# A change to a kernel

A Trainium2 kernel in Tile. Each change is traced through the code before it is run; then its result is given, and at the end why.

## The inputs

From the reference program:

~~~python
D_MODEL = 1024
BATCH = 1
SEQ = 512
DEPTH = 2
D_MIX = 2 * D_MODEL
GROUP_W = D_MIX // 4
CHUNK = 128
Q_BLOCK = 128
ROPE_THETA = 10000.0
EPS = 1e-6
NEG_INF = -1e30
RET_HEADS = 4
RET_DK = 64
RET_DV = GROUP_W // RET_HEADS
DIFF_HEADS = 4
DIFF_DK = 64
DIFF_DV = GROUP_W // DIFF_HEADS
SSD_HEAD_DIM = 64
SSD_HEADS = GROUP_W // SSD_HEAD_DIM
SSD_GROUPS = 2
SSD_STATE = 128
SSD_CONV = 4
SSD_XBC = GROUP_W + 2 * SSD_GROUPS * SSD_STATE
MLSTM_HEADS = 4
MLSTM_DH = GROUP_W // MLSTM_HEADS
MLSTM_CONV = 4
RET_COLS = 2 * RET_HEADS * RET_DK + 2 * GROUP_W
DIFF_COLS = 4 * GROUP_W
SSD_COLS = SSD_XBC + SSD_HEADS + GROUP_W
MLSTM_COLS = 2 * GROUP_W + GROUP_W + GROUP_W + 2 * MLSTM_HEADS + GROUP_W
IN_COLS = RET_COLS + DIFF_COLS + SSD_COLS + MLSTM_COLS
kernel_name = 'hymba_style_retention_diffattn_ssd_mlstm'
_first_inputs = setup_inputs
_narrow_inputs = setup_inputs
~~~

The reference program's inputs, by name, type and shape:

~~~text
x: float32 [1, 512, 1024]
norm_w: float32 [2, 1024]
w_in: float32 [2, 1024, 7696]
w_out: float32 [2, 2048, 1024]
diff_lambda: float32 [2, 4, 64]
diff_norm_w: float32 [2, 128]
ssd_conv_w: float32 [2, 4, 1024]
ssd_conv_b: float32 [2, 1024]
ssd_dt_bias: float32 [2, 8]
ssd_a_log: float32 [2, 8]
ssd_d: float32 [2, 8]
ssd_norm_w: float32 [2, 512]
mlstm_conv_w: float32 [2, 4, 1024]
mlstm_conv_b: float32 [2, 1024]
mlstm_gate_b: float32 [2, 8]
mlstm_norm_w: float32 [2, 512]
final_norm_w: float32 [1024]
~~~

## The kernel

This version passes the check below. Parts that the changes do not touch are left out, as marked.

~~~python
import math
import heapq
from contextlib import ExitStack
import numpy as np
import concourse.bass as bass
import concourse.tile as tile
from concourse import bass_utils, mybir
from concourse._compat import with_exitstack
F32 = mybir.dt.float32
F32R = mybir.dt.float32r
BF16 = mybir.dt.bfloat16
AF = mybir.ActivationFunctionType
ALU = mybir.AluOpType
AX = mybir.AxisListType
P = 128
S = 512
D = 1024
NT = S // P
KD = D // P
DEPTH = 2
GW = 512
EPS = 1e-6
NEG = -1e30
RQ, RV, RZ = 0, 512, 1024
DQ, DK, DV, DZ = 1536, 2048, 2560, 3072
XS, BC, DT, SZ = 3584, 4096, 4608, 4616
MQ, MK, MV, MO, MG, MZ = 5128, 5640, 6152, 6664, 7176, 7184
BLOCKS = [("mv", MV), ("mo", MO), ("mq", MQ), ("mk", MK), ("mz", MZ),
          ("dq", DQ), ("dk", DK), ("dv", DV), ("dz", DZ),
          ("xs", XS), ("bc", BC), ("sz", SZ),
          ("rqk", RQ), ("rv", RV), ("rz", RZ)]
BIDX = {n: i for i, (n, _) in enumerate(BLOCKS)}
GROUPS = {"r": 0, "d": 1, "s": 2, "m": 3}
R_DNW, R_SNW, R_MNW, R_GB, R_AL, R_SD, R_LAM = 0, 128, 640, 1152, 1168, 1176, 1184
R_W = 1184
ORDER = ["mv", "gates", "mq", "mk", "mlstm", "mo", "mz", "dk", "dq", "diff", "dv", "dz", "m", "xs", "bc", "ssd", "d",
         "rqk", "sz", "rv", "rz", "ret", "s", "r"]
QS = 4
W = {'norm': 9.0, 'g1': 1.5, 'g2': 7.3, 'g3': 1.8, 'g4': 10.4, 'mB': 1.8, 'mC': 1.3, 'mN': 5.0, 'mF': 9.6, 'sB': 10.2,
     'sN': 0.0, 'sF': 6.1, 'rC': 2.3, 'rN': 0.0, 'rF': 9.8, 'dT': 9.14, 'dN': 1.0, 'dM': 3.0, 'dV': 6.68, 'dF': 15.46,
     'm0': 5.3, 's0': 8.8, 'dT1': 0.6, 'dN1': 1.0, 'hp': 100, 'he': 100, 'hr': 50, 'hd': 50, 'dS': 4.7, 'dQ': 6.0,
     'ha': 50}
C_ID, C_TRI, C_TRIL, C_DEC, C_QW, C_KW, C_CC, C_SS, C_SG, C_CD = (
    0, 128, 256, 384, 896, 1152, 1156, 1668, 2180, 2196)
C_W = 2198
def _consts():
    c = np.zeros((P, C_W), np.float32)
    i = np.arange(P)
    c[:, C_ID:C_ID + P] = np.eye(P)
    c[:, C_TRI:C_TRI + P] = i[:, None] <= i[None, :]
    c[:, C_TRIL:C_TRIL + P] = np.where(i[:, None] >= i[None, :], 0.0, NEG)
    log_g = np.log(1.0 - np.exp2(-5.0 - np.arange(4)))
    rel = i[None, :] - i[:, None]
# ... lines 54 to 64 left out
    c[:, C_CC:C_CC + S] = np.tile(cos.T, (4, 1))
    c[:, C_SS:C_SS + S] = np.tile(np.concatenate([-sin.T, sin.T], 0), (2, 1))
# ... lines 67 to 69 left out
class Trunk:
    def __init__(self, ctx, tc, aps, dbg=None):
# ... lines 72 to 74 left out
        mk = lambda n, b, **k: ctx.enter_context(tc.tile_pool(name=n, bufs=b, **k))
        self.cp = mk("cp", 1)
        self.pool = mk("pool", 1)
        self.ps = mk("ps", 1, space=bass.MemoryType.PSUM)
        self.banks = [(0.0, b) for b in range(8)]
        self.bank = {}
        self.n = 0
        self.clk = 0.0
        self.heap = []
        self.done = set()
    def mm(self, out, lhsT, rhs, start=True, stop=True, share=1.0, **kw):
        n = 1
        for d in rhs.shape[1:]:
            n *= d
        self.clk += max(n, 64 if lhsT.dtype == F32 else 256) / 2400.0 * (4 if lhsT.dtype == F32 else 1) * share
        self.nc.tensor.matmul(out, lhsT=lhsT, rhs=rhs, start=start, stop=stop, **kw)
    def tr(self, out, src, ident=None):
        self.clk += 0.107
        self.nc.tensor.transpose(out, src, self.ident if ident is None else ident)
    def later(self, delay, fn):
        self.n += 1
        heapq.heappush(self.heap, (self.clk + delay, self.n, fn))
    def spawn(self, gen, delay=0.0):
        def step():
            for w in gen:
                self.later(w, step)
                return
        self.later(delay, step)
    def due(self):
        while self.heap and self.heap[0][0] <= self.clk:
            heapq.heappop(self.heap)[2]()
    def drive(self, filler):
        for w in filler:
            self.due()
            if w == "wait":
                assert self.heap
                t, _, fn = heapq.heappop(self.heap)
                self.clk = max(self.clk, t)
                fn()
        while self.heap:
            t, _, fn = heapq.heappop(self.heap)
            self.clk = max(self.clk, t)
            fn()
    def wait(self, key):
        while key not in self.done:
            yield "wait"
    def t(self, tag, shape, dt=F32, bufs=None):
        self.n += 1
        return self.pool.tile(shape, dt, tag=tag, name=f"{tag}_{self.n}", bufs=bufs)
    def pg(self):
        return self.t("w", [P, 512], bufs=7)
    def ev(self):
        return self.t("e", [P, 512], bufs=4)
    def sm(self, shape, dt=F32, tag=None, bufs=8):
        w = int(np.prod(shape[1:]))
        tag = tag or ("s4" if w <= 8 else "s64")
        return self.t(tag, shape, dt, bufs=bufs)
    def psum(self, tag="S"):
        self.n += 1
        _, b = heapq.heappop(self.banks)
        p = self.ps.tile([P, 512], F32, tag=f"b{b}", name=f"ps{tag}_{self.n}", bufs=1)
        self.bank[id(p)] = p, b
        return p
    def free(self, *ps):
        for p in ps:
            q, b = self.bank.pop(id(p))
            assert q is p
            heapq.heappush(self.banks, (self.clk, b))
    def setup(self):
        nc = self.nc
        self.h = [self.cp.tile([P, D], F32, name=f"h{t}") for t in range(NT)]
        for half in range(2):
            hs = slice(half * 512, (half + 1) * 512)
            nc.sync.dma_start(out=self.h[0][:, hs], in_=self.x[0:P, hs])
        self.load_nw(0, nc.sync)
        cst = self.cp.tile([P, C_W], F32, name="cst")
        nc.sync.dma_start(out=cst[:, 0:P], in_=self.cst[:, 0:P])
        self.rest = lambda: nc.sync.dma_start(out=cst[:, P:], in_=self.cst[:, P:])
        self.c = lambda o, w, p=P: cst[:p, o:o + w]
        self.ident = self.c(C_ID, P)
        self.ones = self.cp.tile([P, P], F32, name="ones")
        nc.vector.memset(self.ones, 1.0)
        p = self.psum()
        for _ in range(12):
            self.mm(p[:, 0:P], lhsT=self.ones, rhs=self.ones)
        self.free(p)
        self.nhalf = self.cp.tile([P, 8], F32, name="nhalf")
        nc.vector.memset(self.nhalf, -0.5)
        self.zrow = self.cp.tile([4, P], F32, name="zrow")
        nc.vector.memset(self.zrow, 0.0)
    def setup2(self):
        nc = self.nc
        self.cap = self.cp.tile([P, P], F32, name="cap")
        nc.vector.tensor_scalar(self.cap, self.c(C_TRI, P), 1.0, -NEG, ALU.subtract, ALU.mult)
        self.mlow = self.c(C_TRIL, P)
    def rsqrt(self, out, m, n):
        self.nc.gpsimd.tensor_tensor(out=out, in0=m, in1=self.nhalf[:, :n], op=ALU.pow)
    def bc(self, ap, n):
        return ap.unsqueeze(2).to_broadcast([ap.shape[0], ap.shape[1], n])
    def norm_stats(self, t, cuts=(0, 512, D)):
# ... lines 175 to 178 left out
        for i in range(n):
# ... lines 180 to 184 left out
            if i < n - 1:
                nc.vector.tensor_scalar(m, ms[:, i:i + 1], e, None, ALU.add)
                e = m
            else:
                nc.vector.tensor_scalar(m, ms[:, i:i + 1], e, 1.0 / D, ALU.add, ALU.mult)
        r = self.sm([P, 1])
        self.rsqrt(r, m, 1)
        return r
    def load_nw(self, l, eng):
        self.nw = [self.t("bcm", [P, 512], bufs=2) for _ in range(2)]
        for half in range(2):
            eng.dma_start(out=self.nw[half],
                          in_=self.nrm[l:l + 1, half * 512:(half + 1) * 512].to_broadcast([P, 512]))
    def params(self, l):
        nc = self.nc
        self.l = l
        if l:
            self.load_nw(l, nc.scalar)
        self.loads(l)
        self.spawn(self.params2(l), 12.0)
    def loads(self, l):
        nc = self.nc
        rows = self.t("rows", [P, R_W], bufs=1)
        nc.sync.dma_start(out=rows, in_=self.rows[l:l + 1, 0:R_W].to_broadcast([P, R_W]))
        lam = self.t("w", [P, 256], bufs=7)
        nc.sync.dma_start(out=lam, in_=self.rows[l:l + 1, R_LAM:R_LAM + 256].to_broadcast([P, 256]))
        cv = self.t("cv", [P, 2, 8, 5], bufs=2)
        nc.sync.dma_start(out=cv, in_=self.convp[l])
        self.prm = rows, lam, cv
# ... lines 214 to 236 left out
    def norm_in(self):
        self.uh = self.t("uh", [P, KD, S], F32R, bufs=1)
        self.ul = self.t("ul", [P, KD, S], F32R, bufs=1)
# ... lines 240 to 264 left out
    def split_half(self, raw, j, vector=False):
        nc = self.nc
        hi = self.t("whi", [P, 512], F32R, bufs=10)
        lo = self.t("wlo", [P, 512], F32R, bufs=10)
        with self.tc.high_priority(W["hp"]):
            (nc.vector.tensor_copy if vector else nc.scalar.copy)(out=hi, in_=raw)
            eng = nc.vector if j else nc.gpsimd
            eng.tensor_tensor(out=lo, in0=raw, in1=hi.bitcast(F32), op=ALU.subtract)
        return hi, lo
    def split_w(self, src, g):
        raw = self.t("raw", [P, 2, 512], bufs=2)
        self.nc.sync.dma_start(out=raw, in_=src)
        return [self.split_half(raw[:, j, :], 1) for j in range(2)]
    def load_block(self, name):
        b = BIDX[name]
        return [q for g in range(4) for q in self.split_w(self.win[self.l, b, :, 2 * g:2 * g + 2, :], g)]
    def start(self, evac):
        nc = self.nc
        E = mybir.EngineType
        b = BIDX["mv"]
        w = []
        def run(g, n=None):
            for i, _ in enumerate(g):
                if n and i == n - 1:
                    return
        with self.tc.manual_schedule(engines={E.Activation, E.DVE, E.Pool, E.SP}):
# ... lines 291 to 311 left out
            first = [(int(x[1]), ("hl".index(x[0]),)) for x in hl.split()]
            pr = [self.proj_tok("mv", evac, w, (t,), None if t else first) for t in range(NT)]
            run(n[0], 3)
            split(0, 1)
# ... lines 316 to 341 left out
    def steps_of(self, tiles, staggered):
        h = KD // 2 if staggered else KD
        for i, t in enumerate(tiles):
            if not i:
                yield from ((t, k) for k in range(h))
            for k in range(h, KD):
                yield t, k
                if i + 1 < len(tiles):
                    yield tiles[i + 1], k - h
            if not staggered and i + 1 < len(tiles):
                yield from ((tiles[i + 1], k) for k in range(KD))
    def proj_tok(self, name, evac, w=None, toks=range(NT), order=None):
        w = w or self.load_block(name)
        steps = [(t, k, parts) for t in toks for k, parts in order] if order else \
                [(t, k, (0, 1)) for t, k in self.steps_of(list(toks), name != "mv")]
        banks, n = {}, {}
        for t, k, parts in steps:
            if t not in banks:
                yield from self.wait(("u", self.l, t))
                banks[t] = self.psum("pj")
                n[t] = 0
            p = banks[t]
            ts_ = slice(t * P, (t + 1) * P)
            for part in parts:
                for u in (self.uh,) if part else (self.uh, self.ul):
                    n[t] += 1
                    self.mm(p, lhsT=u[:, k, ts_], rhs=w[k][part], start=(n[t] == 1), stop=(n[t] == 3 * KD))
            yield
            if n[t] == 3 * KD:
                evac(t, p)
                self.free(p)
                self.done.add((name, self.l, t))
    def proj_feat(self, name, evac):
        w = self.load_block(name)
        banks = {}
        for f, k in self.steps_of(range(4), True):
            p = banks[f] if k else banks.setdefault(f, self.psum("pj"))
            fs = slice(f * P, (f + 1) * P)
            hi, lo = w[k][0][:, fs], w[k][1][:, fs]
            self.mm(p, lhsT=hi, rhs=self.uh[:, k, :], start=(k == 0), stop=False)
            self.mm(p, lhsT=hi, rhs=self.ul[:, k, :], start=False, stop=False)
            self.mm(p, lhsT=lo, rhs=self.uh[:, k, :], start=False, stop=(k == KD - 1))
            yield
            if k == KD - 1:
                evac(f, p)
                self.free(p)
    def ev_silu(self, dst, tag, bufs, nwt=None):
        nc = self.nc
        def f(t, p):
            th = self.ev()
            nc.scalar.activation(th, p, AF.Tanh, scale=0.5)
            z = self.t(tag, [P, 512], bufs=bufs)
            nc.vector.scalar_tensor_tensor(z, th, 1.0, p, ALU.add, ALU.mult)
            if nwt is not None:
                nwt(z)
            dst.append(z)
        return f
    def ev_tanh(self, dst):
        def f(t, p):
            z = self.t("z", [P, 512], bufs=8)
            self.nc.scalar.activation(z, p, AF.Tanh, scale=0.5)
            dst.append(z)
        return f
    def ev_v(self, dst):
        def f(t, p):
            v = self.t("v", [P, 4, 129], bufs=4)
            vf = v.rearrange("p a b -> p (a b)")[:, 0:512]
            self.nc.scalar.copy(out=vf, in_=p)
            dst.append(vf)
        return f
    def ev_vaug(self, dst):
        def f(t, p):
            v = self.t("v", [P, 4, 129], bufs=4)
            self.nc.gpsimd.memset(v[:, :, 128:129], 1.0)
            self.nc.scalar.copy(out=v[:, :, 0:128], in_=p.rearrange("p (a b) -> p a b", a=4))
            dst.append(v)
        return f
    def ev_conv(self, dst, which, f0, last=None):
        nc = self.nc
        def f(j, p):
            w = self.cvh[:, which, f0 + j, :]
            acc = self.ev()
            with self.tc.high_priority(W["he"]):
                if j == last:
                    x = self.ev()
                    nc.scalar.copy(out=x, in_=p)
                    p = x
                nc.scalar.activation(acc, p, AF.Identity, scale=w[:, 3:4], bias=w[:, 4:5])
                for s in (1, 2, 3):
                    nc.vector.scalar_tensor_tensor(acc[:, s:], p[:, 0:S - s], w[:, 3 - s:4 - s], acc[:, s:],
                                                   ALU.mult, ALU.add)
            th = self.ev()
            nc.scalar.activation(th, acc, AF.Tanh)
            o = self.t("ft", [P, 512], bufs=11)
            nc.vector.scalar_tensor_tensor(o, th, 1.0, acc, ALU.add, ALU.mult)
            dst.append(o)
        return f
    def ev_rope(self, sink, scale=1.0):
        nc = self.nc
        def f(j, p):
            x = self.ev()
            with self.tc.high_priority(W["hr"]):
                for q in range(4):
                    o = q ^ 1
                    nc.scalar.activation(x[q * 32:q * 32 + 32, :], p[o * 32:o * 32 + 32, :], AF.Copy, scale=scale)
                r = self.t("ft", [P, 512], bufs=11)
                nc.vector.scalar_tensor_tensor(r, p, scale, self.c(C_CC, S), ALU.mult, ALU.mult)
            nc.gpsimd.tensor_tensor(out=x, in0=x, in1=self.c(C_SS, S), op=ALU.mult)
            nc.vector.tensor_tensor(out=r, in0=r, in1=x, op=ALU.add)
            sink(j, r)
        return f
    def tr4(self, srcs):
        p = self.psum()
        for j, s in enumerate(srcs):
            self.tr(p[:, j * P:(j + 1) * P], s)
        return p
    def finish_mix(self, mix):
        nc = self.nc
        p = self.tr4([mix[:, j * P:(j + 1) * P] for j in range(4)])
        mh = self.t("mh", [P, 512], F32R, bufs=4)
        ml = self.t("ml", [P, 512], F32R, bufs=4)
        nc.scalar.copy(out=mh, in_=p)
        nc.vector.tensor_tensor(out=ml, in0=p, in1=mh.bitcast(F32), op=ALU.subtract)
        self.free(p)
        return mh, ml
    def out_proj(self, g, mixt, tok_outer=False, after=None, cut=False, heads=False):
        nc = self.nc
        gi = GROUPS[g]
        w = [[x for q in range(2) for x in self.split_w(self.wout[self.l, gi, half, :, 2 * q:2 * q + 2, :], 2 * half + q)]
             for half in range(2)]
        l = self.l
        order = [(t, hf) for t in range(NT) for hf in range(2)] if tok_outer else \
                [(t, hf) for hf in range(2) for t in range(NT)]
        for t, hf in order:
            if hf == 0 or not tok_outer:
                yield from self.wait((g, l, t))
            m = lambda t, k: [x[:, t * P:(t + 1) * P] for x in mixt[k]] if heads else \
                [x[:, k * P:(k + 1) * P] for x in mixt[t]]
            cuts = self.cuts if cut and t == NT - 1 else (0, 512, D)
            for c0, c1 in zip(cuts, cuts[1:]):
                if c0 // 512 != hf:
                    continue
                bank = self.psum("pj")
                p = bank[:, 0:c1 - c0]
                cs = slice(c0 - hf * 512, c1 - hf * 512)
                for k in range(4):
                    hi, lo = w[hf][k]
                    mh, ml = m(t, k)
                    self.mm(p, lhsT=mh, rhs=hi[:, cs], start=(k == 0), stop=False)
                    self.mm(p, lhsT=ml, rhs=hi[:, cs], start=False, stop=False)
                    self.mm(p, lhsT=mh, rhs=lo[:, cs], start=False, stop=(k == 3))
                    yield
                hs = self.h[t][:, c0:c1]
                nc.vector.tensor_tensor(out=hs, in0=p, in1=hs, op=ALU.add)
                self.free(bank)
            if tok_outer and hf == 1:
                self.spawn(after(t))
    def gates_w(self):
        nc = self.nc
        raw = self.t("graw", [P, KD, 16], bufs=1)
        nc.scalar.dma_start(out=raw, in_=self.wg[self.l])
        wg = self.t("gw", [P, KD, 32], F32R, bufs=1)
        nc.scalar.copy(out=wg[:, :, 0:16], in_=raw)
        nc.vector.tensor_tensor(out=wg[:, :, 16:32], in0=raw, in1=wg[:, :, 0:16].bitcast(F32), op=ALU.subtract)
        self.wg_ = wg
    def gates(self):
        nc = self.nc
        if self.l:
# ... lines 510 to 517 left out
        nc.scalar.copy(out=gf, in_=p[0:32, :])
        self.free(p)
        yield W["g1"]
        pt = self.psum()
        for t in range(NT):
# ... lines 523 to 526 left out
        nc.vector.tensor_tensor(out=x, in0=pt[:, 0:64].rearrange("p (t j) -> p t j", t=NT),
                                in1=self.rw(R_GB, 16).unsqueeze(1).to_broadcast([P, NT, 16]), op=ALU.add)
        self.free(pt)
        ax = s()
        nc.vector.scalar_tensor_tensor(ax, x, -1.0, x, ALU.mult, ALU.max)
# ... lines 532 to 549 left out
        nc.vector.tensor_tensor(out=a[:, :, 0:8], in0=dt, in1=self.aneg.unsqueeze(1).to_broadcast([P, NT, 8]),
                                op=ALU.mult)
        yield W["g2"]
        pc = self.psum()
        af = a.rearrange("p t j -> p (t j)")
# ... lines 555 to 607 left out
        nc.sync.dma_start(out=self.gdr, in_=grow)
        yield W["g4"]
        pm = self.psum()
        for t in range(NT):
            self.tr(pm[:, t * 96:(t + 1) * 96], mr[:, t * P:(t + 1) * P], self.ident[0:96, 0:96])
        mt = self.t("mt", [P, NT, 96], bufs=1)
        nc.vector.tensor_copy(out=mt, in_=pm[:, 0:384].rearrange("p (t j) -> p t j", t=NT))
        self.free(pm)
        g16 = lambda: self.t("g16", [P, NT, 4], bufs=6)
        self.al, self.mu = al, mt[:, :, 32:36]
# ... lines 618 to 628 left out
        nc.scalar.activation(q3, q3, AF.Exp)
        self.done.add(("gates", self.l))
    def emit(self, l, t, g, mix, dst):
        if g in self.dbg:
            self.nc.sync.dma_start(out=self.dbg[g][l, t * P:(t + 1) * P, :], in_=mix)
        dst.append(self.finish_mix(mix))
        self.done.add((g, l, t))
    def bcast(self, src, n, t, tag, bufs):
        b = self.t(tag, [P, n, P], bufs=bufs)
        self.nc.sync.dma_start(out=b, in_=src[:, t * P:(t + 1) * P].unsqueeze(0).to_broadcast([P, n, P]))
        return b
    def pause(self, key):
        while key not in self.done:
            yield 0.4
    def mlstm(self, v, th, zs, q, k, res):
# ... lines 644 to 646 left out
        st = None
        yield from self.pause(("gates", l))
        for t in range(NT):
            ts_ = slice(t * P, (t + 1) * P)
            gb = self.bcast(self.gdr, 4, t, "bcm", 2)
            if t:
# ... lines 653 to 655 left out
                for h in range(4):
                    nc.gpsimd.tensor_tensor(out=qw[:, h * P:(h + 1) * P], in0=qw[:, h * P:(h + 1) * P],
                                            in1=q[h][:, ts_], op=ALU.mult)
            w = self.pg()
            for h in range(4):
                nc.vector.scalar_tensor_tensor(w[:, h * P:(h + 1) * P], gb[:, h, :], self.al[:, t, h:h + 1], self.cap,
                                               ALU.add, ALU.min)
            nc.scalar.activation(w, w, AF.Exp)
            s = self.psum("S")
            for h in range(4):
                self.mm(s[:, h * P:(h + 1) * P], lhsT=k[h][:, ts_], rhs=q[h][:, ts_])
            pt = self.pg()
            nc.vector.scalar_tensor_tensor(pt, s, sc, w, ALU.mult, ALU.mult)
            self.free(s)
            if t < NT - 1:
                kt = self.tr4([k[h][:, ts_] for h in range(4)])
                kw = self.pg()
                nc.vector.scalar_tensor_tensor(kw.rearrange("p (h d) -> p h d", h=4),
                                               kt.rearrange("p (h d) -> p h d", h=4), sc,
                                               self.bc(self.ws[:, t, :], P), ALU.mult, ALU.mult)
                self.free(kt)
            yield W["mB"]
            yield from self.pause(("mo", l, t))
            num = [self.psum("acc"), self.psum("acc")]
            for h in range(4):
                o = num[h // 2][:, (h % 2) * 129:(h % 2) * 129 + 129]
                self.mm(o, lhsT=pt[:, h * P:(h + 1) * P], rhs=v[t][:, h, :], start=True, stop=(t == 0))
                if t:
                    self.mm(o, lhsT=qw[:, h * P:(h + 1) * P], rhs=st[:, h, :], start=False, stop=True)
            if t < NT - 1:
                yield W["mC"]
                cu = [self.psum("S"), self.psum("S")]
                ns = self.t("state", [P, 4, 129], bufs=2)
                co = [cu[h // 2][:, (h % 2) * 129:(h % 2) * 129 + 129] for h in range(4)]
                for h in range(4):
                    self.mm(co[h], lhsT=kw[:, h * P:(h + 1) * P], rhs=v[t][:, h, :])
                for h in range(4):
                    if t == 0:
                        nc.scalar.copy(out=ns[:, h, :], in_=co[h])
                    else:
                        nc.vector.scalar_tensor_tensor(ns[:, h, :], st[:, h, :], self.cdm[:, t, h:h + 1], co[h],
                                                       ALU.mult, ALU.add)
                self.free(*cu)
                st = ns
            nv = [n[:, 0:258].rearrange("p (h e) -> p h e", h=2) for n in num]
            den = self.sm([P, 4])
            for j in range(2):
                nc.scalar.activation(den[:, 2 * j:2 * j + 2], nv[j][:, :, 128], AF.Abs)
            g = self.pg()
            for j in range(2):
                nc.vector.scalar_tensor_tensor(g[:, j * 256:(j + 1) * 256].rearrange("p (h e) -> p h e", h=2),
                                               th[t][:, j * 256:(j + 1) * 256].rearrange("p (h e) -> p h e", h=2),
                                               1.0, nv[j][:, :, 0:128], ALU.add, ALU.mult)
            self.free(*num)
            r = self.sm([P, 4])
            nc.vector.tensor_tensor(out=r, in0=den, in1=self.em[:, t, :], op=ALU.max)
            nc.vector.reciprocal(out=r, in_=r)
            bs = self.sm([P, 4, 6], tag="bs", bufs=2)
            mv = self.sm([P, 4, 2])
            for h in range(4):
                nc.vector.bn_stats(out=bs[:, h, :], in_=g[:, h * P:(h + 1) * P])
            for h in range(4):
                nc.vector.bn_aggr(out=mv[:, h, :], in_=bs[:, h, :])
            f = self.sm([P, 4])
            nc.vector.scalar_tensor_tensor(f, r, 0.25, r, ALU.mult, ALU.mult)
            nc.vector.tensor_tensor(out=f, in0=f, in1=mv[:, :, 1], op=ALU.mult)
# ... lines 722 to 724 left out
            nc.vector.scalar_tensor_tensor(f2, f2, 0.25, r, ALU.mult, ALU.mult)
            for h in range(4):
                hs = slice(h * P, (h + 1) * P)
                nc.vector.tensor_scalar(g[:, hs], g[:, hs], mv[:, h, 0:1], f2[:, h:h + 1], ALU.subtract, ALU.mult)
            self.spawn(self.fin_m(t, g, zs, res, l))
            yield W["mN"]
    def fin_m(self, t, g, zs, res, l):
        yield from self.pause(("mz", l, t))
        mix = self.pg()
        self.nc.gpsimd.tensor_tensor(out=mix, in0=g, in1=zs[t], op=ALU.mult)
        yield W["mF"]
        self.emit(l, t, "m", mix, res)
    def fin(self, l, t, g, mix, res, zs, key, w):
        yield from self.pause((key, l, t))
        self.nc.gpsimd.tensor_tensor(out=mix, in0=mix, in1=zs[t], op=ALU.mult)
        yield w
        self.emit(l, t, g, mix, res)
    def ssd(self, xs, bm, cm, zs, res):
        nc = self.nc
        l = self.l
        st = None
        b8 = lambda ap: self.bc(ap, 64)
        v8 = lambda ap: ap.rearrange("p (h d) -> p h d", h=8)
        for t in range(NT):
            ts_ = slice(t * P, (t + 1) * P)
            ab = [self.bcast(self.adr[g * 4:g * 4 + 4, :], 4, t, "bcm", 2) for g in range(2)]
            px = self.tr4([xs[j][:, ts_] for j in range(4)])
            xt = self.pg()
            nc.scalar.copy(out=xt, in_=px)
            self.free(px)
            xdt = self.pg()
            nc.gpsimd.tensor_tensor(out=v8(xdt), in0=v8(xt), in1=b8(self.dt_[:, t, :]), op=ALU.mult)
            cb = self.psum("S")
            for g in range(2):
                self.mm(cb[:, g * P:(g + 1) * P], lhsT=bm[g][:, ts_], rhs=cm[g][:, ts_])
            es = []
            for g in range(2):
                e = self.pg()
                for j in range(4):
                    h = g * 4 + j
                    nc.vector.scalar_tensor_tensor(e[:, j * P:(j + 1) * P], ab[g][:, j, :], self.ncs[:, t, h:h + 1],
                                                   self.cap, ALU.add, ALU.min)
                nc.scalar.activation(e, e, AF.Exp)
                ev = e.rearrange("p (h l) -> p h l", h=4)
                nc.vector.tensor_tensor(out=ev, in0=ev,
                                        in1=cb[:, g * P:(g + 1) * P].unsqueeze(1).to_broadcast([P, 4, P]),
                                        op=ALU.mult)
                es.append(e)
            self.free(cb)
            if t < NT - 1:
                pb = self.tr4([bm[g][:, ts_] for g in range(2)])
                bt = self.t("bt", [P, 256], bufs=2)
                nc.scalar.copy(out=bt, in_=pb[:, 0:256])
                self.free(pb)
                xds = self.pg()
                nc.gpsimd.tensor_tensor(out=v8(xds), in0=v8(xdt), in1=b8(self.ds[:, t, :]), op=ALU.mult)
            yd = self.pg()
            nc.gpsimd.tensor_tensor(out=v8(yd), in0=v8(xt), in1=b8(self.rw(R_SD, 8)), op=ALU.mult)
            yield W["sB"]
            y = self.psum("acc")
            for h in range(8):
                self.mm(y[:, h * 64:(h + 1) * 64], lhsT=es[h // 4][:, (h % 4) * P:(h % 4 + 1) * P],
                        rhs=xdt[:, h * 64:(h + 1) * 64])
            if t:
# ... lines 789 to 792 left out
                nc.vector.tensor_tensor(out=v8(y2), in0=v8(yo), in1=b8(self.ea[:, t, :]), op=ALU.mult)
                self.free(yo)
                nc.gpsimd.tensor_tensor(out=yd, in0=yd, in1=y2, op=ALU.add)
            if t < NT - 1:
                cu = self.psum("S")
# ... lines 798 to 802 left out
                if t == 0:
                    nc.scalar.copy(out=ns, in_=cu)
                else:
                    nc.gpsimd.tensor_tensor(out=v8(ns), in0=v8(st), in1=b8(self.cd[:, t, :]), op=ALU.mult)
                    nc.vector.tensor_tensor(out=ns, in0=cu, in1=ns, op=ALU.add)
                self.free(cu)
                st = ns
            nc.vector.tensor_tensor(out=yd, in0=y, in1=yd, op=ALU.add)
            self.free(y)
            self.spawn(self.fin_s(t, yd, zs, res, l))
            yield W["sN"]
    def fin_s(self, t, yd, zs, res, l):
        nc = self.nc
        yield from self.pause(("sz", l, t))
        nc.vector.tensor_tensor(out=yd, in0=yd, in1=zs[t], op=ALU.mult)
        ms = self.sm([P, 1])
        junk = self.t("e", [P, 512], BF16, bufs=4)
# ... lines 820 to 823 left out
        self.rsqrt(f, m, 1)
        mix = self.pg()
        nc.vector.tensor_scalar(f, f, 0.5, None, ALU.mult)
        nc.vector.scalar_tensor_tensor(mix, yd, f, self.rw(R_SNW, 512), ALU.mult, ALU.mult)
        yield W["sF"]
        self.emit(l, t, "s", mix, res)
    def retention(self, qk, v, zs, res):
        nc = self.nc
        l = self.l
        st = None
        v4 = lambda ap: ap.rearrange("p (h d) -> p h d", h=4)
        hr = lambda h: slice((h % 2) * 64, (h % 2) * 64 + 64)
        hc = lambda h: slice((h // 2) * P, (h // 2 + 1) * P)
        for t in range(NT):
            ts_ = slice(t * P, (t + 1) * P)
            if t:
                qw = self.t("cbs", [P, 256], bufs=1)
                for j in range(2):
                    nc.gpsimd.tensor_tensor(out=qw[:, j * P:(j + 1) * P], in0=qk[j][:, ts_],
                                            in1=self.c(C_QW + j * P, P), op=ALU.mult)
            s = [self.psum("S"), self.psum("S")]
            for h in range(4):
                self.mm(s[h % 2][:, hc(h)], lhsT=qk[2 + h // 2][hr(h), ts_], rhs=qk[h // 2][hr(h), ts_])
            sd = self.pg()
            for j in range(2):
                nc.vector.tensor_tensor(out=sd[:, j * 256:(j + 1) * 256], in0=s[j][:, 0:256],
                                        in1=self.c(C_DEC + j * 256, 256), op=ALU.mult)
            self.free(*s)
            if t < NT - 1:
                kw = self.t("bt", [P, 256], bufs=2)
                p = self.tr4([qk[2 + j][:, ts_] for j in range(2)])
                nc.vector.tensor_tensor(out=v4(kw), in0=v4(p[:, 0:256]), in1=self.bc(self.c(C_KW, 4), 64),
                                        op=ALU.mult)
                self.free(p)
            yield W["rC"]
            ob = [self.psum("acc"), self.psum("acc")]
            o = [ob[h % 2][:, hc(h)] for h in range(4)]
# ... lines 861 to 865 left out
            if t:
                for h in range(4):
                    self.mm(o[h], lhsT=qw[hr(h), (h // 2) * P:(h // 2 + 1) * P],
                            rhs=st[hr(h), (h // 2) * P:(h // 2 + 1) * P], start=False, stop=(h >= 2), share=0.5,
                            skip_group_check=True)
            if t < NT - 1:
                cu = self.psum("S")
                for h in range(4):
                    self.mm(cu[hr(h), (h // 2) * P:(h // 2 + 1) * P], lhsT=kw[:, h * 64:(h + 1) * 64],
                            rhs=v[t][:, h * P:(h + 1) * P])
                ns_ = self.t("state", [P, 4, 129], bufs=2)
                ns = ns_.rearrange("p a b -> p (a b)")[:, 0:256]
                if t == 0:
                    nc.scalar.copy(out=ns, in_=cu[:, 0:256])
                else:
                    for j in range(2):
                        js = slice(j * P, (j + 1) * P)
                        nc.vector.scalar_tensor_tensor(ns[:, js], st[:, js], self.c(C_CD + j, 1), cu[:, js],
                                                       ALU.mult, ALU.add)
                self.free(cu)
                st = ns
            ms = self.sm([P, 4])
            junk = self.t("e", [P, 512], BF16, bufs=4)
            for h in range(4):
                hs = slice(h * P, (h + 1) * P)
                nc.scalar.activation(junk[:, hs], o[h], AF.Square, accum_out=ms[:, h:h + 1])
            m = self.sm([P, 4])
            nc.vector.tensor_scalar(m, ms, 1.0 / P, EPS, ALU.mult, ALU.add)
            f = self.sm([P, 4])
            self.rsqrt(f, m, 4)
            nc.vector.tensor_scalar(f, f, 0.5, None, ALU.mult)
            mix = self.pg()
            for j in range(2):
                nc.vector.tensor_tensor(out=v4(mix)[:, j::2, :], in0=ob[j][:, 0:256].rearrange("p (h d) -> p h d", h=2),
                                        in1=self.bc(f[:, j::2], P), op=ALU.mult)
            self.free(*ob)
            self.spawn(self.fin(l, t, "r", mix, res, zs, "rz", W["rF"]))
            yield W["rN"]
    def split(self, x, tag, bufs):
        nc = self.nc
        hi, lo = [self.t(tag, [P, 512], dt, bufs=bufs).bitcast(F32R) for dt in [F32R if tag == "qs" else F32] * 2]
        nc.scalar.copy(out=hi, in_=x)
        nc.vector.tensor_tensor(out=lo, in0=x, in1=hi.bitcast(F32), op=ALU.subtract)
        return hi, lo
    def split_k(self, dst):
        return lambda h, x: dst.append(self.split(x, "ft", 11))
    def diff(self, q, k, v, zs, res):
        nc = self.nc
        l = self.l
        for h in range(4):
            yield from self.pause(("dq", l, h))
            qp = self.split(q[h], "qs", QS)
            yield W["dQ"]
            o = self.psum("acc")
            r = self.sm([P, NT, 2], tag="rsum")
            ca = self.sm([P, NT])
            for t in range(NT):
# ... lines 923 to 926 left out
                sj = [self.psum("S"), self.psum("S")]
                for i, (a, b) in enumerate(((0, 0), (0, 1), (1, 0))):
                    for j, s in enumerate(sj):
                        own = slice(j * 64, j * 64 + 64)
                        self.mm(s[:, 0:n], lhsT=qp[a][own, ts_], rhs=k[h][b][own, 0:n], start=(i == 0), stop=(i == 2),
                                share=0.5)
                with self.tc.high_priority(W["hd"]):
                    for j, s in enumerate(sj):
                        nc.vector.tensor_tensor(out=s[:, ts_], in0=s[:, ts_], in1=self.mlow, op=ALU.add)
                        nc.vector.tensor_reduce(out=nm[:, j:j + 1], in_=s[:, 0:n], axis=AX.X, op=ALU.max, negate=True)
                        nc.scalar.activation(pe[j][:, 0:n], s[:, 0:n], AF.Exp, bias=nm[:, j:j + 1],
                                             accum_out=r[:, t, j:j + 1])
                        self.free(s)
                    rr = self.sm([P, 1])
                    nc.vector.reciprocal(out=rr, in_=r[:, t, 1:2])
                    nc.vector.scalar_tensor_tensor(ca[:, t:t + 1], rr, r[:, t, 0:1], self.nlam, ALU.mult, ALU.mult)
                    a = pe[0]
                    nc.vector.scalar_tensor_tensor(a[:, 0:n], pe[1][:, 0:n], ca[:, t:t + 1], pe[0][:, 0:n],
                                                   ALU.mult, ALU.add)
                self.spawn(self.diff_av(l, t, h, a, o, v), W["dT"] + t * W["dT1"])
                yield W["dN"] + t * W["dN1"]
            self.spawn(self.diff_fin(h, o, r, zs, res, l))
            yield W["dM"]
    def diff_av(self, l, t, h, a, o, v):
        nc = self.nc
        n = (t + 1) * P
        pa = self.tr4([a[:, j * P:(j + 1) * P] for j in range(t + 1)])
        at = self.pg()
        with self.tc.high_priority(W["ha"]):
            if t % 2:
                nc.scalar.copy(out=at[:, 0:n], in_=pa[:, 0:n])
            else:
                nc.vector.tensor_copy(out=at[:, 0:n], in_=pa[:, 0:n])
        self.free(pa)
        yield W["dV"]
        yield from self.pause(("dv", l, t))
        hs = slice(h * P, (h + 1) * P)
        for j in range(t + 1):
            self.mm(o[:, t * P:n], lhsT=at[:, j * P:(j + 1) * P], rhs=v[j][:, hs], start=(j == 0), stop=(j == t))
        self.done.add(("av", l, t, h))
    def diff_fin(self, h, o, r, zs, res, l):
        nc = self.nc
        for t in range(NT):
            yield from self.pause(("av", l, t, h))
        hs = slice(h * P, (h + 1) * P)
        ms = self.sm([P, NT])
# ... lines 973 to 976 left out
        ri = self.sm([P, NT])
        nc.vector.reciprocal(out=ri, in_=r[:, :, 0])
        m = self.sm([P, NT])
        nc.vector.scalar_tensor_tensor(m, ri, 1.0 / P, ri, ALU.mult, ALU.mult)
        nc.vector.tensor_tensor(out=m, in0=m, in1=ms, op=ALU.mult)
        nc.vector.tensor_scalar(m, m, EPS, None, ALU.add)
        f = self.sm([P, NT])
        self.rsqrt(f, m, NT)
        nc.vector.tensor_tensor(out=f, in0=f, in1=ri, op=ALU.mult)
        mix = self.pg()
        nc.vector.tensor_tensor(out=mix.rearrange("p (t d) -> p t d", t=NT), in0=o.rearrange("p (t d) -> p t d", t=NT),
                                in1=self.bc(f, P), op=ALU.mult)
        self.free(o)
        for t in range(NT):
            yield from self.pause(("dz", l, t))
            ts_ = slice(t * P, (t + 1) * P)
            nc.gpsimd.tensor_tensor(out=mix[:, ts_], in0=mix[:, ts_], in1=zs[t][:, hs], op=ALU.mult)
        yield W["dF"]
        res.append(self.finish_mix(mix))
        if h == 3:
            for t in range(NT):
                self.done.add(("d", l, t))
    def filler(self, depth):
        for l in range(depth):
            if l == 0:
                self.l = 0
                self.norm_in()
            steps = self.layer(l, l == depth - 1)
            for name in ORDER:
                yield from steps[name]()
    def layer(self, l, last):
        nc = self.nc
        mv, th, mq, mk, mz, rm = [], [], [], [], [], []
        dv, dz, dq, dk, rd = [], [], [], [], []
        xs, bc, sz, rs = [], [], [], []
        qk, rv, rz, rr = [], [], [], []
        first = [True]
        def begin():
            if l:
                yield from self.proj_tok("mv", self.ev_vaug(mv))
            else:
                yield from self.start(self.ev_vaug(mv))
                self.spawn(self.params2(0))
        def mixer(gen, delay=0.0):
            def f():
                self.spawn(gen(), delay)
                return ()
            return f
        def times_mnw(z):
            nc.gpsimd.tensor_tensor(out=z, in0=z, in1=self.rw(R_MNW, 512), op=ALU.mult)
        def times_dnw(z):
            z = z.rearrange("p (h d) -> p h d", h=4)
            nc.gpsimd.tensor_tensor(out=z, in0=z, in1=self.dnw.unsqueeze(1).to_broadcast([P, 4, P]), op=ALU.mult)
        def got_q(h, x):
            dq.append(x)
            self.done.add(("dq", l, h))
        def after(t):
            if last:
                return self.final_t(t)
            if first[0]:
                first[0] = False
                self.params(l + 1)
                self.norm_in()
            return self.norm_in_t(t)
        def end():
            if last:
                self.load_nw(DEPTH, nc.scalar)
            yield from self.out_proj("r", rr, True, after, last)
        tok = lambda name, evac: lambda: self.proj_tok(name, evac)
        feat = lambda name, evac: lambda: self.proj_feat(name, evac)
# ... lines 1047 to 1097 left out
def trunk_kernel(ctx: ExitStack, tc, aps, dbg=None, depth=DEPTH):
    k = Trunk(ctx, tc, aps, dbg)
    with tc.manual_schedule(engines={mybir.EngineType.PE}):
        k.drive(k.filler(depth))
# ... lines 1102 to 1117 left out
_OUTS = [((1, S, D), "float32")]
def kernel(**inputs):
# ... lines 1120 to 1123 left out
    for name, a in _layout({k: np.asarray(v) for k, v in inputs.items()}).items():
        arrays[f"in_{name}_dram"] = a
        args.append(nc.dram_tensor(f"in_{name}_dram", a.shape, mybir.dt.from_np(a.dtype), kind="ExternalInput").ap())
    for i, (shape, dtype) in enumerate(_OUTS):
        args.append(nc.dram_tensor(f"out_{i}_dram", shape, mybir.dt.from_np(np.dtype(dtype)),
# ... lines 1129 to 1134 left out
~~~

## The check

Each version is built for the chip and then run in the instruction-level simulator with its race detector on. The run must end, and the outputs must be finite and agree with the reference within bounds. A version can fail by a data race, a semaphore race, a deadlock, NaN or inf, wrong values, a read of memory that it has not written, or a refusal by the build. The simulator fills memory that was never written with NaN and refuses most reads of bytes that still belong to an earlier tile. Tile gives a tile its slot at its first write; tiles of one tag take their slots in the order in which the code first writes them, while other ready work may be reordered; a deadlock over slots is found when the kernel is built. The race detector takes semaphore waits and drains, with what follows from them, as order. Queue order serves between TensorE's matmuls and transposes, except in the row-tile case below; on another engine it does not order a compute instruction's write after an earlier compute instruction's read, whatever the distance. It also counts as data races, when nothing orders them, two engines on one PSUM bank and 32-partition quadrant, reads included; two matmuls from different row tiles of one tiling mode into one bank and quadrant; and two Pool instructions in which different Q7 cores both read or both write the same 16 partitions, the cores being counted from each operand's start partition. A wait on an engine's compute instruction covers its earlier compute instructions. Most reads of SBUF or PSUM bytes last written under another tensor's name are refused, padding included.

## Change 1, to the kernel above

~~~diff
--- before.py
+++ after.py
@@ -34,11 +34,11 @@
 R_DNW, R_SNW, R_MNW, R_GB, R_AL, R_SD, R_LAM = 0, 128, 640, 1152, 1168, 1176, 1184
 R_W = 1184
 ORDER = ["mv", "gates", "mq", "mk", "mlstm", "mo", "mz", "dk", "dq", "diff", "dv", "dz", "m", "xs", "bc", "ssd", "d",
-         "rqk", "sz", "rv", "rz", "ret", "s", "r"]
+         "rqk", "sz", "rv", "ret", "rz", "s", "r"]
 QS = 4
-W = {'norm': 9.0, 'g1': 1.5, 'g2': 7.3, 'g3': 1.8, 'g4': 10.4, 'mB': 1.8, 'mC': 1.3, 'mN': 5.0, 'mF': 9.6, 'sB': 10.2,
-     'sN': 0.0, 'sF': 6.1, 'rC': 2.3, 'rN': 0.0, 'rF': 9.8, 'dT': 9.14, 'dN': 1.0, 'dM': 3.0, 'dV': 6.68, 'dF': 15.46,
-     'm0': 5.3, 's0': 8.8, 'dT1': 0.6, 'dN1': 1.0, 'hp': 100, 'he': 100, 'hr': 50, 'hd': 50, 'dS': 4.7, 'dQ': 6.0,
+W = {'norm': 9.0, 'g1': 1.5, 'g2': 7.3, 'g3': 1.8, 'g4': 12.4, 'mB': 1.8, 'mB3': 3.0, 'mC': 1.3, 'mN': 5.0, 'mF': 9.6, 'sB': 10.2,
+     'sN': 0.0, 'sF': 7.3, 'rC': 2.3, 'rN': 4.0, 'rF': 6.0, 'dT': 9.14, 'dN': 1.0, 'dM': 3.0, 'dV': 6.68, 'dF': 14.0,
+     'm0': 6.4, 's0': 8.8, 'dT1': 0.6, 'dN1': 1.0, 'hp': 100, 'he': 100, 'hr': 50, 'hd': 50, 'dS': 4.7, 'dQ': 6.0,
      'ha': 50}
 C_ID, C_TRI, C_TRIL, C_DEC, C_QW, C_KW, C_CC, C_SS, C_SG, C_CD = (
     0, 128, 256, 384, 896, 1152, 1156, 1668, 2180, 2196)
@@ -135,11 +135,11 @@
         p = self.ps.tile([P, 512], F32, tag=f"b{b}", name=f"ps{tag}_{self.n}", bufs=1)
         self.bank[id(p)] = p, b
         return p
-    def free(self, *ps):
+    def free(self, *ps, lag=1.0):
         for p in ps:
             q, b = self.bank.pop(id(p))
             assert q is p
-            heapq.heappush(self.banks, (self.clk, b))
+            heapq.heappush(self.banks, (self.clk + lag, b))
     def setup(self):
         nc = self.nc
         self.h = [self.cp.tile([P, D], F32, name=f"h{t}") for t in range(NT)]
@@ -369,7 +369,7 @@
             yield
             if n[t] == 3 * KD:
                 evac(t, p)
-                self.free(p)
+                self.free(p, lag=1.5)
                 self.done.add((name, self.l, t))
     def proj_feat(self, name, evac):
         w = self.load_block(name)
@@ -384,7 +384,7 @@
             yield
             if k == KD - 1:
                 evac(f, p)
-                self.free(p)
+                self.free(p, lag=3.0)
     def ev_silu(self, dst, tag, bufs, nwt=None):
         nc = self.nc
         def f(t, p):
@@ -462,7 +462,7 @@
         ml = self.t("ml", [P, 512], F32R, bufs=4)
         nc.scalar.copy(out=mh, in_=p)
         nc.vector.tensor_tensor(out=ml, in0=p, in1=mh.bitcast(F32), op=ALU.subtract)
-        self.free(p)
+        self.free(p, lag=1.5)
         return mh, ml
     def out_proj(self, g, mixt, tok_outer=False, after=None, cut=False, heads=False):
         nc = self.nc
@@ -666,7 +666,7 @@
                 self.mm(s[:, h * P:(h + 1) * P], lhsT=k[h][:, ts_], rhs=q[h][:, ts_])
             pt = self.pg()
             nc.vector.scalar_tensor_tensor(pt, s, sc, w, ALU.mult, ALU.mult)
-            self.free(s)
+            self.free(s, lag=2.0)
             if t < NT - 1:
                 kt = self.tr4([k[h][:, ts_] for h in range(4)])
                 kw = self.pg()
@@ -674,7 +674,7 @@
                                                kt.rearrange("p (h d) -> p h d", h=4), sc,
                                                self.bc(self.ws[:, t, :], P), ALU.mult, ALU.mult)
                 self.free(kt)
-            yield W["mB"]
+            yield W["mB" if t < NT - 1 else "mB3"]
             yield from self.pause(("mo", l, t))
             num = [self.psum("acc"), self.psum("acc")]
             for h in range(4):
@@ -706,7 +706,7 @@
                 nc.vector.scalar_tensor_tensor(g[:, j * 256:(j + 1) * 256].rearrange("p (h e) -> p h e", h=2),
                                                th[t][:, j * 256:(j + 1) * 256].rearrange("p (h e) -> p h e", h=2),
                                                1.0, nv[j][:, :, 0:128], ALU.add, ALU.mult)
-            self.free(*num)
+            self.free(*num, lag=2.0)
             r = self.sm([P, 4])
             nc.vector.tensor_tensor(out=r, in0=den, in1=self.em[:, t, :], op=ALU.max)
             nc.vector.reciprocal(out=r, in_=r)
@@ -770,7 +770,7 @@
                                         in1=cb[:, g * P:(g + 1) * P].unsqueeze(1).to_broadcast([P, 4, P]),
                                         op=ALU.mult)
                 es.append(e)
-            self.free(cb)
+            self.free(cb, lag=3.0)
             if t < NT - 1:
                 pb = self.tr4([bm[g][:, ts_] for g in range(2)])
                 bt = self.t("bt", [P, 256], bufs=2)
@@ -936,7 +936,7 @@
                         nc.vector.tensor_reduce(out=nm[:, j:j + 1], in_=s[:, 0:n], axis=AX.X, op=ALU.max, negate=True)
                         nc.scalar.activation(pe[j][:, 0:n], s[:, 0:n], AF.Exp, bias=nm[:, j:j + 1],
                                              accum_out=r[:, t, j:j + 1])
-                        self.free(s)
+                        self.free(s, lag=2.5)
                     rr = self.sm([P, 1])
                     nc.vector.reciprocal(out=rr, in_=r[:, t, 1:2])
                     nc.vector.scalar_tensor_tensor(ca[:, t:t + 1], rr, r[:, t, 0:1], self.nlam, ALU.mult, ALU.mult)
@@ -986,7 +986,7 @@
         mix = self.pg()
         nc.vector.tensor_tensor(out=mix.rearrange("p (t d) -> p t d", t=NT), in0=o.rearrange("p (t d) -> p t d", t=NT),
                                 in1=self.bc(f, P), op=ALU.mult)
-        self.free(o)
+        self.free(o, lag=6.0)
         for t in range(NT):
             yield from self.pause(("dz", l, t))
             ts_ = slice(t * P, (t + 1) * P)
~~~

### Trace

1. The hunks in order.
- `ORDER`: "ret" moves in front of "rz", so the retention generator is spawned before the rz projection is traced. It touches, among others, tags "w" (bufs=7), "e" (4), "bt" (2), "cbs" (1), "state" (2), the PSUM banks and the list `rz`.
- `W`: g4 10.4→12.4, new mB3=3.0, sF 6.1→7.3, rN 0→4.0, rF 9.8→6.0, dF 15.46→14.0, m0 5.3→6.4. These are trace-time delays only.
- `free` gains `lag` (default 1.0), added to the bank's key in `self.banks`.
- Lags are set in `proj_tok` (1.5), `proj_feat` (3.0), `finish_mix` (1.5), mlstm `s` (2.0), mlstm `num` (2.0), ssd `cb` (3.0), diff `s` (2.5) and diff_fin `o` (6.0).
- mlstm's last trip yields `W["mB3"]`.
No instruction, shape or operand is added.

2. Can a lag hand out a bank in use, or empty the heap? `psum` does `_, b = heapq.heappop(self.banks)` and never compares the key with `self.clk`. A bank enters the heap only in `free`, at the same line as before. The lag changes only which free bank comes first. The new tile has `tag=f"b{b}"`, `bufs=1`, so its first write waits for the release of the previous tile of that tag. Every `free` follows the last traced read, for example `tensor_tensor(out=mix..., in0=o...)` before `self.free(o, lag=6.0)`. Two live tiles never share a bank.

3. Row tiles. The Trainium skill, "PSUM — Partial Sum Buffer", states that different row tiles must not access one bank at the same time. Retention's score heads h=0,2 use rows 0-63 into `s[0]`, and h=1,3 use rows 64-127 into `s[1]`; `ob[h % 2]` is split the same way. Diff writes `sj[j]` from `own`. These are two separate pops, so always two banks. Can a bank last written by row tile 0 be reused by row tile 64? The reuse waits for a VectorE or ScalarE reader, which itself waited for the earlier matmul, so semaphores order the pair.

4. `W["mB" if t < NT - 1 else "mB3"]`: t=0,1,2 give 1.8, t=3 gives 3.0, and the key exists.

5. Does retention read lists before they are filled? `mixer` spawns and returns `()`. "ret" follows "rv", and `yield from` runs `proj_tok("rv")` to its end, so `rv` holds 4 tiles and `qk` holds 4 from "rqk". `zs[t]` is read only in `fin`, behind `yield from self.pause((key, l, t))` with key "rz". `proj_tok` adds `(name, self.l, t)` after `evac`, which appends. The read therefore follows the write. The step table, with any spawn delay for "ret", is left out of `layer`.

6. PSUM count while rz and ret overlap. `steps_of` with `staggered` holds 2 "pj" banks. Retention holds none over `yield W["rC"]`, since `s` and `p` are freed first. After that yield it takes `ob` (2) and `cu` (1) and frees them before `yield W["rN"]`. The peak is 2+3 = 5. SSD holds no printed bank across its yields and takes at most a few inside one step; steps of different generators do not overlap in trace. `finish_mix` takes and frees one. The total stays under 8.

7. Clock by hand. An F32R matmul with n=512 costs 512/2400 = 0.213, so a block of 96 costs 20.5. With "bc" ending at T, ssd is spawned, "d" covers 20.5, rqk, sz and rv 61.5, and rz starts near T+82 plus mixer work. SSD starts after its delay (s0=8.8, use left out). Each SSD trip costs sB=10.2 plus its own F32 matmuls, about 2 to 3, so four trips end near T+60. `fin_s` waits for ("sz", l, t), which completes near T+61 plus mixer work, and emits 7.3 later. Rv lasts 20.5, so SSD's "w" tiles are read before rz begins. Tags "bt" and "state", shared with SSD, are then free of pending readers.

8. Staggered rz. Tile 0 finishes after 4+7 = 11 steps plus one interleaved, about 12×0.64 = 7.7 of projection time; tiles 1, 2, 3 finish at about 12.8, 17.9 and 20.5. Retention's F32 matmuls cost 0.213 each (half that with `share=0.5`), about 0.85+0.2 before rC and up to 2.1 after. One trip lasts about 1.1+2.3+2.1+4.0 = 9.5, of which about 6.3 is projection time.

9. Tag "w", 7 slots. Is a new tile written, ahead in the fixed PE order of a reader whose tile holds the slot it needs? Number the allocations.
- t=0: sd0 (1), mix0 (2) at projection time about 2.3. `fin` pauses until rz0 at 7.7, multiplies, and emits 6.0 later.
- t=1: sd1 (3) at about 6.3, mix1 (4) at about 8.6.
- emit0 falls at wall 6.0 after rz0, projection time about 11 to 12.
- t=2: sd2 (5) at about 12.6, mix2 (6) at about 15.
- rz1 at 12.8, emit1 around 17.
- t=3: sd3 (7) at about 19, mix3 (8) at about 21.
Each `sd` is read by the `o` matmuls in its own trip (lines left out). At most two or three `mix` tiles and one `sd` are live together. Allocation 8 comes after sd0 and mix0 are long released, so the count holds whichever free slot is taken.

10. Could "w" tiles also arrive from elsewhere? `lam` of the next layer comes with `after`, inside "r". If `ev_silu` for rz uses tag "z" (bufs=8; the argument is left out), sz and rz need 8 tiles, and the earlier ones have their readers traced as before.

11. Tag "mh"/"ml", 4 slots: the tight place. SSD's four results are held until `out_proj("s")`, which follows rz. Retention's emit0 now falls inside rz (step 9), so mh0 and ml0 of "r" need a slot that frees only when "s" matmuls have run. `order` for "s" is half-outer, so tile 0 is last read at (t=0, hf=1), the fifth group, about 10.2 to 12.8 into "s".

12. What stands behind that wait? `nc.scalar.copy(out=mh, in_=p)` and the `ml` subtract read a bank `p` that `self.free(p, lag=1.5)` returns at once. The heap hands out the lowest key, so the bank returns after about 7 further pops. Any PE write to it waits for the copy, and PE order is fixed by `manual_schedule(engines={PE})`.

13. Pops after emit0 at projection time about 12: retention t=2 takes `s` (2), `p` (1), `ob` (2), `cu` (1); rz takes 1 for tile 3 (tile 2's bank was popped near 8); emit1 takes 1; t=3 takes 4; groups 1 to 5 of "s" take 5. That is 17 pops against 8 banks, all before the reader at (0, hf=1). The bank of emit0 is reissued well before then.

14. The cycle: the matmul into the reissued bank waits for the `mh` copy; the copy waits for a slot; the slot waits for an "s" matmul later in the PE order. Are all 4 slots really held? `emit` of "s" appends four pairs with `bufs=4`, all traced before rz by step 7, and `out_proj("s")` alone reads them. In the old order ret began after rz, and rF=9.8 put emit0 about 2.3+3+9.8 = 15 into "s", past the release at 12.8. That margin is gone.

15. A spawn delay for "ret" in the unseen table would need about 20 to rescue it; no key in `W` names one (m0, s0, dS exist, no r0).

16. Forecast. Banks, lists and tag "w" close. The mh/ml slot cycle of steps 11 to 14 follows from the printed lines and is expected to be found at build as a deadlock.

Verdict before the run: it deadlocks (chance of passing: 7 in 100).

### Result

The version deadlocked.

~~~text
DeadlockException: Deadlock detected!
Tile cbs_1515_4579 (needed by I-4580, InstTensorTensor from kernel.py::842) is waiting for a slot of tag 'cbs' of pool 'pool' (bufs=1); all of that tag's slots are held by cbs_1489_4486.
Tile v_1690_5206 (needed by I-5207, InstMemset from kernel.py::415) is waiting for a slot of tag 'v' of pool 'pool' (bufs=4); all of that tag's slots are held by v_1407_4248, v_1408_4265, v_1683_5136, v_1688_5178.
Tile mh_1482_4467 (needed by I-4469, InstTensorCopy from kernel.py::463) is waiting for a slot of tag 'mh' of pool 'pool' (bufs=4); all of that tag's slots are held by mh_1333_4024, mh_1363_4079, mh_1398_4169, mh_1402_4195.
Tile whi_1535_4621 (needed by I-4623, InstTensorCopy from kernel.py::270) is waiting for a slot of tag 'whi' of pool 'pool' (bufs=10); all of that tag's slots are held by whi_1418_4283, whi_1421_4289, whi_1423_4293, whi_1426_4299, whi_1428_4303, whi_1523_4597, whi_1525_4601, whi_1528_4607, whi_1530_4611, whi_1533_4617.
Tile psacc_1497_4516 (needed by I-4519, InstMatmult from kernel.py::90) is waiting for a slot of tag 'b4' of pool 'ps' (bufs=1); all of that tag's slots are held by psS_1481_4462.
Tile raw_1566_4790 (needed by I-4791, InstDMACopy from kernel.py::276) is waiting for a slot of tag 'raw' of pool 'pool' (bufs=2); all of that tag's slots are held by raw_1532_4615, raw_1537_4625.
If the tiles on a line above must be live at the same time, raise bufs= for their tag or give some of them another tag.
  line 1130, in kernel: with tile.TileContext(nc) as tc:
~~~

## Trying a fix

Steps 11 to 14 found this fault. `mh_1482_4467` waits while `mh_1333_4024` to `mh_1402_4195` hold all four slots; its source `psS_1481_4462` keeps `b4` from `psacc_1497_4516`. Moving "ret" while shortening rF set it off. A repair must order each retention emit after the "s" matmuls that release a pair.

~~~diff
--- before.py
+++ after.py
@@ -495,4 +495,6 @@
                 nc.vector.tensor_tensor(out=hs, in0=p, in1=hs, op=ALU.add)
                 self.free(bank)
+            if hf == 1:
+                self.done.add(("read", g, l, t))
             if tok_outer and hf == 1:
                 self.spawn(after(t))
@@ -739,4 +741,5 @@
         self.nc.gpsimd.tensor_tensor(out=mix, in0=mix, in1=zs[t], op=ALU.mult)
         yield w
+        yield from self.pause(("read", "s", l, t))
         self.emit(l, t, g, mix, res)
     def ssd(self, xs, bm, cm, zs, res):
~~~

The key for tile t is added once its last "s" matmul is traced, so each retention pair needs a slot whose readers stand earlier in the PE order. The multiply by `zs[t]` stays ahead of the pause. Four `mix` tiles may now be held together; with one `sd` that makes five of seven "w" slots. No tile is added. The remaining risk is a left-out user of `fin`, or another fault that this deadlock hid. Chance of passing: 87 in 100.

The patched version passed the check.

The patched version passed the check; it was not run on a chip. The pass confirms the gate and the key that the left-out "s" step must supply. No run parted the move of "ret" from rF. The patch cures the fault and gives up retention emits inside rz. "A repair must order" is too strong: more slots also break the cycle. "five of seven" overcounts: `sd` is likely read before the fourth `mix`. `diff_fin` after dF rests on the clock alone.

## Why change 1 failed

The rule that decides the case comes from the code: in a TensorE order fixed by `manual_schedule(engines={mybir.EngineType.PE})`, a write that waits for a slot must not hold a PSUM bank that is reissued ahead of the matmuls that release the slot. Before the change only the clock and the order of banks in the heap protected these lines: ret was spawned after rz, with rF=9.8.

On a chip. The build stops while the instructions are being ordered, so no program exists and nothing reaches a chip.

The trace in hindsight. Steps 11 to 14 decided it.

Step 8 is false in "Tile 0 finishes after 4+7 = 11 steps plus one interleaved, about 12×0.64 = 7.7" and "12.8, 17.9". Tiles finish at steps 11, 19, 27 and 32: 7.0, 12.2, 17.3 and 20.5. Step 9 inherits the error.

Step 12 puts the reissue too late with "about 7 further pops": rz holds two of the eight banks at that point, so only about five others are free beside the bank of emit0.

Step 13 is right that tile 2's bank is popped near 8 (step 14, after 8.3), but its 17 pops leave out the banks of emit2 and emit3, which also come before the fifth group of "s"; the conclusion stands.

Step 14 is false in "about 2.3+3+9.8 = 15 into "s", past the release at 12.8": the 15 includes the clock time of retention's own matmuls, while the 12.8 is projection time alone, so these numbers do not put emit0 after the release.

Steps 5, 7, 9, 10 and 15 rested on left-out lines. The result settles step 15: no spawn delay rescued it. The patched version orders them by a key, so retention's emits no longer rest on such a clock estimate.

To carry over. When a producer is moved earlier in a schedule with a fixed TensorE order, check each tag it allocates: find the last reader of the tiles holding those slots, and see whether the PSUM bank read by the blocked write is reissued before that reader.
